# A change to a kernel

A Trainium2 kernel in Tile. Each change is traced through the code before it is run; then its result is given, and at the end why.

## The inputs

From the reference program:

~~~python
D_MODEL = 2048
BATCH = 1
SEQ = 256
DEPTH = 1
HEAD_DIM = 128
NORM_EPS = 1e-6
SB_HEADS = 8
SB_WIDTH = SB_HEADS * HEAD_DIM
SB_BLOCK = 128
CONV_WIDTH = 1024
CONV_KERNEL = 31
SGU_WIDTH = 1024
SGU_GROUPS = 8
SGU_CHUNK = 128
DIL_PATTERNS = ((128, 1), (512, 4), (2048, 16))
DIL_NGROUPS = 3
DIL_SLOTS = 8
DIL_WIDTH = DIL_SLOTS * HEAD_DIM
DIL_BLOCK = 128
N_BRANCH = 4
BRANCH_WIDTH = 1024
IN_SIZES = (SB_WIDTH, SB_WIDTH, SB_WIDTH, SB_WIDTH,
            CONV_WIDTH, CONV_WIDTH, CONV_WIDTH,
            SGU_WIDTH, SGU_WIDTH, SGU_WIDTH,
            DIL_NGROUPS * DIL_WIDTH, DIL_NGROUPS * DIL_WIDTH,
            DIL_WIDTH, DIL_WIDTH)
IN_WIDTH = 18432
kernel_name = "hybrid_sb_conv_sgu_dilated_block"
_first_inputs = setup_inputs
_narrow_inputs = setup_inputs
~~~

The reference program's inputs, by name, type and shape:

~~~text
x: float32 [1, 256, 2048]
norm_g: float32 [1, 2048]
w_in: float32 [1, 2048, 18432]
conv_w: float32 [1, 31, 1024]
conv_b: float32 [1, 1024]
conv_ln_g: float32 [1, 1024]
conv_ln_b: float32 [1, 1024]
sgu_ln_g: float32 [1, 1024]
sgu_ln_b: float32 [1, 1024]
sgu_w: float32 [1, 8, 128, 128]
sgu_b: float32 [1, 8, 128]
w_branch: float32 [1, 4, 1024, 2048]
w_gate: float32 [1, 2048, 8192]
b_gate: float32 [1, 8192]
w_out: float32 [1, 2048, 2048]
final_g: float32 [2048]
~~~

## The kernel

This version passes the check below. Parts that the changes do not touch are left out, as marked.

~~~python
from contextlib import ExitStack
import numpy as np
import concourse.bass as bass
import concourse.tile as tile
from concourse import mybir
from concourse._compat import with_exitstack
F32 = mybir.dt.float32
F32R = mybir.dt.float32r
AF = mybir.ActivationFunctionType
ALU = mybir.AluOpType
AX = mybir.AxisListType
P = 128
S = 256
D = 2048
KD = D // P
BW = 1024
KB = BW // P
NH = 8
TAPS = 31
EPS = 1e-6
SCALE = 128 ** -0.5
NEG = -1.0e30
SPLIT_AHEAD = 100
CONV_BEHIND = 100
OFF = dict(a_q=0, a_k=1024, a_v=2048, a_g=3072, b_a=4096, b_b=5120, b_g=6144,
           c_u=7168, c_v=8192, c_g=9216, d_q=10240, d_k=13312, d_v=16384, d_g=17408)
BRANCH = dict(a=0, b=1, c=2, d=3)
def weight_plan():
    plan = []
    for n in ("b_a", "b_b", "b_g", "a_q", "a_k", "a_g", "c_u", "c_g", "d_g", "d_q", "d_k"):
        plan += [("in", OFF[n] // P + i) for i in range(24 if n in ("d_q", "d_k") else 8)]
    for n in ("d_v", "a_v", "c_v"):
        plan += [("inN", OFF[n] // 512 + c, q) for c in range(2) for q in range(4)]
    plan += [("gateN", g, q) for g in range(16) for q in range(4)]
    plan += [("brN", b, c, q) for b in range(4) for c in range(4) for q in range(2)]
    plan += [("out", c, q) for c in range(4) for q in range(4)]
    return plan
C_ID, C_ONE, C_SEL, C_NEGM, C_TRI = 0, 128, 256, 272, 656
C_K = 272
C_N = 784
V_NG, V_CW, V_CB, V_LG, V_LB = 0, 16, 264, 272, 280
V_N = 288
@with_exitstack
def hybrid_block(ctx: ExitStack, tc, w, x, xT, vec, bg, cst, dmask, sgu_wT, sgu_lg, sgu_lb, sgu_b, final_g, out):
    nc = tc.nc
    V, A, T = nc.vector, nc.scalar, nc.tensor
    cp = ctx.enter_context(tc.tile_pool(name="cst", bufs=1))
    big = ctx.enter_context(tc.tile_pool(name="big", bufs=1))
    s_p = ctx.enter_context(tc.tile_pool(name="s", bufs=4))
    ph_p = ctx.enter_context(tc.tile_pool(name="ph", bufs=2))
    v_p = ctx.enter_context(tc.tile_pool(name="v", bufs=1))
    st_p = ctx.enter_context(tc.tile_pool(name="st", bufs=6))
    hi_p = ctx.enter_context(tc.tile_pool(name="hi", bufs=3))
    lo_p = ctx.enter_context(tc.tile_pool(name="lo", bufs=2))
    ev_p = ctx.enter_context(tc.tile_pool(name="ev", bufs=2))
    qk_p = ctx.enter_context(tc.tile_pool(name="qk", bufs=4))
    so_p = ctx.enter_context(tc.tile_pool(name="so", bufs=5))
    sm_p = ctx.enter_context(tc.tile_pool(name="sm", bufs=2))
    dr_p = ctx.enter_context(tc.tile_pool(name="dr", bufs=1, space=bass.MemoryType.DRAM))
    ps_x = ctx.enter_context(tc.tile_pool(name="psx", bufs=1, space=bass.MemoryType.PSUM))
    ps_n = ctx.enter_context(tc.tile_pool(name="psn", bufs=2, space=bass.MemoryType.PSUM))
    ps_t = ctx.enter_context(tc.tile_pool(name="pst", bufs=3, space=bass.MemoryType.PSUM))
    ps_s = ctx.enter_context(tc.tile_pool(name="pss", bufs=2, space=bass.MemoryType.PSUM))
    ctx.enter_context(tc.manual_schedule(engines={mybir.EngineType.PE}))
    index = {e: n for n, e in enumerate(weight_plan())}
    used = set()
    def load_weights(expect, pieces=1, between=None, again=False):
        assert again == (expect in used), expect
        used.add(expect)
        st = st_p.tile([P, 2048], F32, tag="st", name="st")
        n = 2048 // pieces
        for c in range(pieces):
            nc.sync.dma_start(st[:, c * n:(c + 1) * n], w[index[expect]][:, c * n:(c + 1) * n])
            if between is not None:
                between(c)
        return st
    def split(hi, lo, src):
        A.activation(hi, src, AF.Copy)
        V.tensor_sub(lo, src, hi.bitcast(F32))
    def new_hi():
        return hi_p.tile([P, 2048], F32R, tag="hi", name="hi")[:]
    def new_lo():
        return lo_p.tile([P, 2048], F32R, tag="lo", name="lo")[:]
    def split_tile(st):
        hi, lo = new_hi(), new_lo()
        with tc.high_priority(SPLIT_AHEAD):
            split(hi, lo, st[:])
        return hi, lo
    def next_weights(expect):
        return split_tile(load_weights(expect))
    pending = []
    def later(n, fn):
        pending.append([n, fn])
    def tick():
        due = []
        for e in list(pending):
            e[0] -= 1
            if e[0] <= 0:
                pending.remove(e)
                due.append(e[1])
        for fn in due:
            with tc.high_priority(SPLIT_AHEAD):
                fn()
    vec_sb = cp.tile([P, V_N], F32, name="vec_sb")
    nc.scalar.dma_start(vec_sb[:, 0:V_CW], vec[:, 0:V_CW])
    cst_sb = cp.tile([P, C_K], F32, name="cst_sb")
    warm = sm_p.tile([P, 2], F32, tag="rc", bufs=1, name="warm")
    nc.gpsimd.memset(warm[:], 1.0)
    A.activation(warm[:], warm[:], AF.Copy)
    ident = cst_sb[:, C_ID:C_ID + P]
    ones = cst_sb[:, C_ONE:C_ONE + P]
    def phase(name, dtype=F32):
        return ph_p.tile([P, 2048], dtype, tag="ph", name=name)
    def rsqrt(dst, src, n, shape):
        w = shape[1]
        sc = ev_p.tile([P, 2, w], F32, tag="rs" if w == S else f"rs{w}", bufs=1, name="rs")
        vp, sq = sc[:, 0, :], sc[:, 1, :]
        V.tensor_scalar(vp, src, 1.0 / n, EPS, op0=ALU.mult, op1=ALU.add)
        A.activation(sq, vp, AF.Sqrt)
        V.reciprocal(dst, sq)
        if shape[1] == 1:
            V.scalar_tensor_tensor(sq, dst, vp, dst, op0=ALU.mult, op1=ALU.mult)
        else:
            V.tensor_mul(sq, dst, dst)
            V.tensor_mul(sq, sq, vp)
        V.tensor_scalar(sq, sq, -0.5, 1.5, op0=ALU.mult, op1=ALU.add)
        V.tensor_mul(dst, dst, sq)
    xt = [phase(f"xt{i}")[:].rearrange("p (k t) -> p k t", k=KB) for i in range(2)]
    xuh = [s_p.tile([P, KB, S], F32R, tag="s", name=f"xuh{i}") for i in range(2)]
    xul = [s_p.tile([P, KB, S], F32R, tag="s", name=f"xul{i}") for i in range(2)]
    xhl = big.tile([P, KD, 2 * S], F32R, tag="xhl", name="xhl")
    rstd = sm_p.tile([P, S], F32, tag="mean", bufs=1, name="rstd")
    rstd_n = cp.tile([P, 2], F32, name="rstd_n")
    def load_x(k, n):
        nc.sync.dma_start(xt[k // 8][:, k % 8:k % 8 + n, :], xT[:, k:k + n, :])
    def norm_g(k):
        return vec_sb[:, V_NG + k:V_NG + k + 1]
    def split_x(k):
        h, l = xuh[k // 8][:, k % 8, :], xul[k // 8][:, k % 8, :]
        A.activation(h, xt[k // 8][:, k % 8, :], AF.Copy, scale=norm_g(k))
        V.scalar_tensor_tensor(l, xt[k // 8][:, k % 8, :], norm_g(k), h.bitcast(F32), op0=ALU.mult, op1=ALU.subtract)
    def make_h():
        nc.sync.dma_start(cst_sb[:], cst[:, 0:C_K])
        red, rd2 = (so_p.tile([P, 2, S], F32, tag="so", name=n) for n in ("red", "rd2"))
        for q in range(4):
            part = st_p.tile([P, 4, S], F32, tag="st", name="xsq")[:]
            A.activation(part, xt[q // 2][:, 4 * (q % 2):4 * (q % 2) + 4, :], AF.Square)
            V.tensor_reduce((red if q < 2 else rd2)[:, q % 2, :], part.rearrange("p k t -> p t k"), axis=AX.X, op=ALU.add)
        V.tensor_add(red[:], red[:], rd2[:])
        pst = ps_s.tile([P, 512], F32, tag="s", name="pst")
        psn = ps_s.tile([P, 512], F32, tag="s", name="psn")
        T.matmul(pst[:, :S], ones, red[:, 0, :], start=True, stop=False)
        T.matmul(pst[:, :S], ones, red[:, 1, :], start=False, stop=True)
        rsqrt(rstd[:], pst[:, :S], float(D), [P, S])
        for q in range(4):
            for k in range(4 * q, 4 * q + 4):
                xk = xt[k // 8][:, k % 8, :]
                V.scalar_tensor_tensor(xk, xk, norm_g(k), rstd[:], op0=ALU.mult, op1=ALU.mult)
            ks = slice(4 * q, 4 * q + 4)
            split(xhl[:, ks, 0:S], xhl[:, ks, S:2 * S], xt[q // 2][:, 4 * (q % 2):4 * (q % 2) + 4, :])
        for b in range(2):
            T.matmul(psn[:, b:b + 1], rstd[0:1, b * P:(b + 1) * P], ones[0:1, 0:1], start=True, stop=True)
        V.tensor_copy(rstd_n[:], psn[:, 0:2])
    def mm_t(ps, weights, rhs):
        hi, lo = weights
        for k in range(KD):
            o = k * P
            def full(start, stop):
                T.matmul(ps[:], hi[:, o:o + P], rhs[:, k, :], start=start, stop=stop)
            def half():
                T.matmul(ps[:, 0:S], lo[:, o:o + P], rhs[:, k, 0:S], start=False, stop=False)
            if k < KD - 1:
                full(k == 0, False)
                half()
            else:
                half()
                full(False, True)
    def ft(name, i):
        return ("in", OFF[name] // P + i)
    def proj_t(e0, e1, funcs=(None, None), n=0):
        dst = qk_p.tile([P, 2, S], F32, tag="qk", name="dst")
        for j, e in enumerate((e0, e1)):
            ps = ps_t.tile([P, 512], F32, tag="t", name="ps")
            mm_t(ps, next_weights(e), xhl)
            with tc.high_priority(SPLIT_AHEAD):
                bt = ev_p.tile([P, S], F32, tag="bt", name="bt")
                A.activation(bt[:], ps[:, S:2 * S], AF.Copy)
                V.tensor_add(dst[:, j, :], ps[:, 0:S], bt[:])
                if funcs[j] is not None:
                    A.activation(dst[:, j, :], dst[:, j, :], funcs[j])
            step((n + 1) // 2 if j == 0 else n // 2)
        tick()
        return dst
    def mm_n(ps, weights, k0, lh, first, last, tbs=(0, 1)):
        hi, lo = weights
        for kk in range(4):
            o = kk * 512
            for tb in tbs:
                st = first and kk == 0
                sp = last and kk == 3
                T.matmul(ps[tb][:], lh(k0 + kk, 0, tb), hi[:, o:o + 512], start=st, stop=False)
                T.matmul(ps[tb][:], lh(k0 + kk, 0, tb), lo[:, o:o + 512], start=False, stop=False)
                T.matmul(ps[tb][:], lh(k0 + kk, 1, tb), hi[:, o:o + 512], start=False, stop=sp)
    def n_banks(i, name):
        pool, tag = ((ps_n, "n"), (ps_t, "t"))[i % 2]
        return [pool.tile([P, 512], F32, tag=tag, name=name) for _ in range(2)]
    def xu_lh(k, part, tb):
        return (xul if part else xuh)[k // 8][:, k % 8, tb * P:(tb + 1) * P]
    def first_weights(q, expect):
        if q == 0:
            st = load_weights(expect, 4, lambda c: load_x(2 * c, 2) if c < 2 else None)
        elif q == 1:
            st = load_weights(expect, 2, lambda c: load_x(4 + 4 * c, 4))
        else:
            st = load_weights(expect, 1, lambda c: load_x(12, 4) if q == 2 else None)
        n = 512 if q == 0 else 1024
        hi, lo = new_hi(), new_lo()
        for o in range(0, 2048, n):
            for k in range(n // 512):
                split_x(4 * q + o // 512 + k)
            split(hi[:, o:o + n], lo[:, o:o + n], st[:, o:o + n])
        return hi, lo
    sx = {}
    def make_sx():
        def quarter(k0, t0, name):
            q = st_p.tile([P, KB, P], F32, tag="st", name=name)
            V.tensor_add(q[:], xhl[:, k0:k0 + KB, t0:t0 + P].bitcast(F32), xhl[:, k0:k0 + KB, S + t0:S + t0 + P].bitcast(F32))
            return q
        def put(name, src):
            t = s_p.tile([P, 2, KB, P], F32R, tag="s", name=name)
            split(t[:, 0], t[:, 1], src)
            sx[name] = t
# ... lines 233 to 244 left out
    def x_part(name):
        if name in ("a11", "a12", "a22"):
            k0, t0 = (0 if name == "a11" else KB), (P if name == "a22" else 0)
            return lambda k, part: xhl[:, k0 + k, part * S + t0:part * S + t0 + P]
        return lambda k, part: sx[name][:, part, k, :]
    def group(expect, sink, bias=None):
        def tile_of(c, h, j):
            e = expect(c, 2 * h + j)
            return load_weights(e, again=e in used)
        def half(ps, st, name, j, first, last):
            lh = x_part(name)
            hi, lo = split_tile(st)
            for kk in range(4):
                k, o = 4 * j + kk, kk * 512
                for i, (part, w_) in enumerate(((0, hi), (0, lo), (1, hi))):
                    T.matmul(ps[:], lh(k, part), w_[:, o:o + 512], start=first and j == kk == i == 0,
                             stop=last and j == 1 and kk == 3 and i == 2, skip_group_check=name not in ("a11", "s1", "a12"))
        def add_to(st, other):
            with tc.high_priority(SPLIT_AHEAD):
                V.tensor_add(st[:], st[:], other[:])
        def keep(ps, name):
            t = so_p.tile([P, 512], F32, tag="so", name=name)
            with tc.high_priority(SPLIT_AHEAD):
                A.activation(t[:], ps[:], AF.Copy)
            return t
        def done(tb, c, op, a, b, t):
            with tc.high_priority(SPLIT_AHEAD):
                if op is not None:
                    op(t[:], a[:], b[:])
                sink(tb, c, t, op is not None)
        X = ps_x.tile([P, 512], F32, tag="x", name="X")
# ... lines 276 to 283 left out
        Z = ps_n.tile([P, 512], F32, tag="n", name="Z")
# ... lines 285 to 307 left out
        Y = ps_n.tile([P, 512], F32, tag="n", name="Y")
# ... lines 309 to 319 left out
    queue = []
    def step(n=1):
        while n > 0 and queue:
            try:
                next(queue[0])
                n -= 1
            except StopIteration:
                queue.pop(0)
    g_dr = dr_p.tile([4, 2, P, D], F32, name="g_dr")
    y_dr = {b: dr_p.tile([P, KB, S], F32, name=f"y_dr_{b}") for b in BRANCH}
    m_dr = dr_p.tile([2, P, D], F32, name="m_dr")
    bgr = cp.tile([P, 512], F32R, name="bgr")
    sel = cp.tile([P, 16], F32R, name="sel")
    def gate_bias():
        b0 = so_p.tile([P, 512], F32, tag="so", name="b0")
        b1 = so_p.tile([P, 512], F32, tag="so", name="b1")
        nc.gpsimd.dma_start(b0[:], bg[0])
        nc.gpsimd.dma_start(b1[:], bg[1])
        V.tensor_add(b0[:], b0[:], b1[:])
        A.activation(sel[:], cst_sb[:, C_SEL:C_SEL + 16], AF.Copy)
        A.activation(bgr[:], b0[:], AF.Copy)
        V.tensor_sub(bgr[32:64, :], b0[32:64, :], bgr[32:64, :].bitcast(F32))
    def gate_group(b, cc):
        bi = BRANCH[b]
        def sink(tb, c, t, in_sbuf):
            g = t if in_sbuf else so_p.tile([P, 512], F32, tag="so", name="g")
            A.activation(g[:], t[:], AF.Sigmoid)
            o = (2 * cc + c) * 512
            nc.gpsimd.dma_start(g_dr[bi, tb, :, o:o + 512], g[:])
        return group(lambda c, q: ("gateN", bi * 4 + 2 * cc + c, q), sink, bias=bi * 2 + cc)
    def v_group(name, func):
        def sink(tb, c, t, in_sbuf):
            if name not in vs:
                vs[name] = new_v(name)
            A.activation(vs[name][:, tb, c * 512:(c + 1) * 512], t[:], func)
        return group(lambda c, q: ("inN", OFF[name] // 512 + c, q), sink)
    vs = {}
    def new_v(name):
        return v_p.tile([P, 2, BW], F32, tag="v", name=name)
    def put_y(b, h, n, src):
        nc.gpsimd.dma_start(y_dr[b][:, h:h + n, :], src)
    def branch(b, first=False, sink=None, n=0):
        bi = BRANCH[b]
        yf = st_p.tile([P, 2048], F32, tag="st", name="yf")
        nc.sync.dma_start(yf[:], y_dr[b][:].rearrange("p k t -> p (k t)"))
        yhl = [phase(n, F32R) for n in ("yh", "yl")]
        with tc.high_priority(SPLIT_AHEAD):
            split(yhl[0][:], yhl[1][:], yf[:])
        def y_lh(k, part, tb):
            o = k * S + tb * P
            return yhl[part][:, o:o + P]
        for c in range(4):
            psy = n_banks(1 if queue else c, "psy")
            for q in range(2):
                mm_n(psy, next_weights(("brN", bi, c, q)), 4 * q, y_lh, q == 0, q == 1)
                step(n)
            tick()
            o = c * 512
            for tb in range(2):
                g = so_p.tile([P, 512], F32, tag="so", name="gl")
                nc.gpsimd.dma_start(g[:], g_dr[bi, tb, :, o:o + 512])
                V.tensor_mul(g[:], psy[tb][:], g[:])
                if not first:
                    m = so_p.tile([P, 512], F32, tag="so", name="ml")
                    nc.gpsimd.dma_start(m[:], m_dr[tb, :, o:o + 512])
                    V.tensor_add(g[:], g[:], m[:])
                if sink is None:
                    nc.gpsimd.dma_start(m_dr[tb, :, o:o + 512], g[:])
                else:
                    sink(c, tb, g)
    vd = new_v("vd")
    for c in range(2):
        ps = n_banks(c, "psv")
        for q in range(4):
            e = ("inN", OFF["d_v"] // 512 + c, q)
            mm_n(ps, next_weights(e) if c else first_weights(q, e), 4 * q, xu_lh, q == 0, q == 3)
        if c == 0:
            make_h()
        for tb in range(2):
            A.activation(vd[:, tb, c * 512:(c + 1) * 512], ps[tb][:], AF.Copy, scale=rstd_n[:, tb:tb + 1])
    nc.gpsimd.dma_start(vec_sb[:, V_CW:], vec[:, V_CW:])
    gate_bias()
    glu = s_p.tile([P, KB, S], F32, tag="s", name="glu")
    cv = s_p.tile([P, KB, S], F32, tag="s", name="cv")
    taps = [(i, lag) for i in range(8) for lag in range(TAPS)]
    def conv(n):
        for _ in range(min(n, len(taps))):
            i, lag = taps.pop(0)
            t = V_CW + i * TAPS + TAPS - 1 - lag
            wc = vec_sb[:, t:t + 1]
            dst, src = cv[:, i, lag:S], glu[:, i, 0:S - lag]
            with tc.high_priority(-CONV_BEHIND):
                if lag == 0:
                    V.tensor_scalar(dst, src, wc, vec_sb[:, V_CB + i:V_CB + i + 1], op0=ALU.mult, op1=ALU.add)
                else:
                    V.scalar_tensor_tensor(dst, src, wc, dst, op0=ALU.mult, op1=ALU.add)
    for i in range(8):
        ab = proj_t(ft("b_a", i), ft("b_b", i), (None, AF.Sigmoid))
        V.tensor_mul(glu[:, i, :], ab[:, 0, :], ab[:, 1, :])
        conv(8)
    ph = [phase(f"ph_d{i}")[:] for i in range(2)]
    dmv, e0, pT = ph[0][:, 0:1152], ph[0][:, 1152:1536].rearrange("p (g t) -> p g t", g=3), ph[0][:, 1536:1920]
    e1 = ph[1][:, 0:768].rearrange("p (g t) -> p g t", g=3)
    nc.gpsimd.dma_start(dmv, dmask)
    def d_head(h, sg, n):
        sm = sm_p.tile([P, 16], F32, tag="sm", name="sm")
        def scores(g, qk, qs):
            s = ps_s.tile([P, 512], F32, tag="s", name="s")
            T.matmul(s[:, 0:P], qk[:, 0, 0:P], qk[:, 1, 0:P], start=True, stop=True)
            hi, lo = qs
            T.matmul(s[:, P:P + S], hi[:, 0, P:S], hi[:, 1, :], start=True, stop=False)
            T.matmul(s[:, P:P + S], hi[:, 0, P:S], lo[:, 1, :], start=False, stop=False)
            T.matmul(s[:, P:P + S], lo[:, 0, P:S], hi[:, 1, :], start=False, stop=True)
            V.tensor_tensor_reduce(e0[:, g, :], s[:, 0:P], dmv[:, g * P:(g + 1) * P], 1.0, -3.0e38,
                                   op0=ALU.add, op1=ALU.max, accum_out=sm[:, g:g + 1])
            V.tensor_tensor_reduce(e1[:, g, :], s[:, P:P + S], dmv[:, 384 + g * S:384 + (g + 1) * S], 1.0, -3.0e38,
                                   op0=ALU.add, op1=ALU.max, accum_out=sm[:, 3 + g:4 + g])
            if g == 2:
                softmax()
        def softmax():
            V.tensor_reduce(sm[:, 6:8], sm[:, 0:6].rearrange("p (b g) -> p b g", b=2), axis=AX.X, op=ALU.max)
            V.tensor_scalar(sm[:, 8:10], sm[:, 6:8], -SCALE, None, op0=ALU.mult)
            for b, e in enumerate((e0, e1)):
                A.activation(e, e, AF.Exp, bias=sm[:, 8 + b:9 + b], scale=SCALE, accum_out=sm[:, 10 + b:11 + b])
            V.reciprocal(sm[:, 12:14], sm[:, 10:12])
            for b, e in enumerate((e0, e1)):
                V.tensor_add(e[:, 0, :], e[:, 0, :], e[:, 1, :])
                V.tensor_add(e[:, 0, :], e[:, 0, :], e[:, 2, :])
                V.tensor_scalar(e[:, 0, :], e[:, 0, :], sm[:, 12 + b:13 + b], None, op0=ALU.mult)
            later(1, transpose)
        def transpose():
            pp = ps_s.tile([P, 512], F32, tag="s", name="pp")
            T.transpose(pp[:, 0:P], e0[:, 0, :], ident)
            T.transpose(pp[:, P:2 * P], e1[:, 0, 0:P], ident)
            T.transpose(pp[:, 2 * P:3 * P], e1[:, 0, P:S], ident)
            A.activation(pT, pp[:, 0:384], AF.Copy)
            later(1, values)
        def values():
            o = ps_s.tile([P, 512], F32, tag="s", name="o")
            T.matmul(o[:, 0:S], vd[:, 0, h * P:(h + 1) * P], pT[:, 0:S], start=True, stop=False)
            T.matmul(o[:, P:S], vd[:, 1, h * P:(h + 1) * P], pT[:, S:384], start=False, stop=True)
            V.tensor_mul(sg[:, h % 2, :], o[:, 0:S], sg[:, h % 2, :])
            if h % 2:
                put_y("d", h - 1, 2, sg[:])
        for g in range(3):
            qk = proj_t(ft("d_q", 8 * g + h), ft("d_k", 8 * g + h), n=n)
            conv(8)
            qs = [qk_p.tile([P, 2, S], F32R, tag=n, bufs=1, name=n) for n in ("qh", "ql")]
            with tc.high_priority(SPLIT_AHEAD):
                split(qs[0][:], qs[1][:], qk[:])
            later(1, lambda g=g, qk=qk, qs=qs: scores(g, qk, qs))
    def bc8(ap):
        return ap.unsqueeze(1).to_broadcast([P, KB, S])
    def chan_red(src):
        red = ev_p.tile([P, S], F32, tag="bt", name="red")
        V.tensor_reduce(red[:], src.rearrange("p c t -> p t c"), axis=AX.X, op=ALU.add)
        return red
    def chan_sum(red):
        ps = ps_s.tile([P, 512], F32, tag="s", name="pcs")
        T.matmul(ps[:, 0:S], ones, red[:], start=True, stop=True)
        return ps
    def conv_norm():
        red = chan_red(cv[:])
        later(1, lambda: conv_norm2(red))
    def conv_norm2(red):
        pm = chan_sum(red)
        mean = sm_p.tile([P, S], F32, tag="mean", bufs=1, name="mean")
        A.activation(mean[:], pm[:, 0:S], AF.Copy, scale=1.0 / BW)
        V.tensor_sub(cv[:], cv[:], bc8(mean[:]))
        csq = s_p.tile([P, KB, S], F32, tag="s", name="csq")
        A.activation(csq[:], cv[:], AF.Square)
        red = chan_red(csq[:])
        later(1, lambda: conv_norm3(red))
    def conv_norm3(red):
        pv = chan_sum(red)
        rs = sm_p.tile([P, S], F32, tag="mean", bufs=1, name="rs")
        rsqrt(rs[:], pv[:, 0:S], float(BW), [P, S])
        V.tensor_mul(cv[:], cv[:], bc8(rs[:]))
        for i in range(8):
            A.activation(cv[:, i, :], cv[:, i, :], AF.Silu, bias=vec_sb[:, V_LB + i:V_LB + i + 1],
                         scale=vec_sb[:, V_LG + i:V_LG + i + 1])
        put_y("b", 0, KB, cv[:])
        make_sx()
    for h0 in range(0, NH, 2):
        sg = proj_t(ft("d_g", h0), ft("d_g", h0 + 1), (AF.Silu, AF.Silu))
        conv(8)
        if h0 == 6:
            conv(len(taps))
            conv_norm()
            queue += [gate_group("d", 0), gate_group("d", 1), v_group("a_v", AF.Copy)]
        d_head(h0, sg, 0)
        d_head(h0 + 1, sg, 6 if h0 == 6 else 0)
    for i in range(0, 8, 2):
        bg = proj_t(ft("b_g", i), ft("b_g", i + 1), (AF.Silu, AF.Silu), n=6)
        cn = qk_p.tile([P, 2, S], F32, tag="qk", name="cn")
        nc.gpsimd.dma_start(cn[:], y_dr["b"][:, i:i + 2, :])
        V.tensor_mul(bg[:], bg[:], cn[:])
        put_y("b", i, 2, bg[:])
    while queue:
        step()
    queue += [gate_group(b, cc) for b in "ba" for cc in range(2)]
    branch("d", first=True, n=1)
    va = vs["a_v"]
    ph, pr = phase("ph_a")[:], phase("pr_a", F32R)[:]
    negm, tri = ph[:, 0:384], ph[:, 384:512]
    zm, sp = (ph[:, 512 + 768 * i:1280 + 768 * i].rearrange("p (j t) -> p j t", j=2) for i in range(2))
    sph, spl = (pr[:, 256 + 768 * i:1024 + 768 * i].rearrange("p (j t) -> p j t", j=2) for i in range(2))
    tri_r, ones_r = pr[:, 0:P], pr[:, P:2 * P]
    nc.gpsimd.dma_start(ph[:, 0:512], cst[:, C_NEGM:C_NEGM + 512])
    A.activation(tri_r, tri, AF.Copy)
    A.activation(ones_r, ones, AF.Copy)
    def a_pair(h0):
        sg = proj_t(ft("a_g", h0), ft("a_g", h0 + 1), (AF.Silu, AF.Silu), n=4)
        def scores(j, qk):
            z = ps_s.tile([P, 512], F32, tag="s", name="z")
            T.matmul(z[:, 0:S], qk[:, 1, 0:P], qk[:, 0, :], start=True, stop=True)
            T.matmul(z[:, S:384], qk[:, 1, P:S], qk[:, 0, P:S], start=True, stop=True)
            V.scalar_tensor_tensor(zm[:, j, :], z[:, 0:384], SCALE, negm, op0=ALU.mult, op1=ALU.add)
            if j:
                A.activation(sp, zm, AF.Abs)
                A.activation(sp, sp, AF.Exp, scale=-1.0)
                A.activation(sp, sp, AF.Ln, bias=1.0)
                V.scalar_tensor_tensor(sp, zm, 0.0, sp, op0=ALU.max, op1=ALU.add)
                split(sph, spl, sp)
                later(1, sums)
        def sums():
            for j in range(2):
                c = ps_s.tile([P, 512], F32, tag="s", name="cc")
                T.matmul(c[:, 0:384], tri_r, sph[:, j, :], start=True, stop=False)
                T.matmul(c[:, P:S], ones_r, sph[:, j, S:384], start=False, stop=False)
                T.matmul(c[:, P:S], ones_r, spl[:, j, S:384], start=False, stop=False)
                T.matmul(c[:, 0:384], tri_r, spl[:, j, :], start=False, stop=True)
                V.tensor_sub(zm[:, j, :], zm[:, j, :], c[:, 0:384])
            A.activation(zm, zm, AF.Exp)
            later(1, values)
        def values():
            o = ps_s.tile([P, 512], F32, tag="s", name="o")
            for j in range(2):
                h = h0 + j
                T.matmul(o[:, j * S:(j + 1) * S], va[:, 0, h * P:(h + 1) * P], zm[:, j, 0:S],
                         start=True, stop=False)
                T.matmul(o[:, j * S + P:(j + 1) * S], va[:, 1, h * P:(h + 1) * P], zm[:, j, S:384],
                         start=False, stop=True)
            V.tensor_mul(sg[:], o[:].rearrange("p (j t) -> p j t", j=2), sg[:])
            put_y("a", h0, 2, sg[:])
        for j in range(2):
            qk = proj_t(ft("a_q", h0 + j), ft("a_k", h0 + j), n=4)
            later(1, lambda j=j, qk=qk: scores(j, qk))
    for h0 in range(0, NH, 2):
        a_pair(h0)
    while queue:
        step()
        tick()
    while pending:
        tick()
    queue += [v_group("c_v", AF.Gelu_apprx_tanh), gate_group("c", 0), gate_group("c", 1)]
    branch("b", n=1)
    branch("a", n=1)
    swb = phase("swb")[:].rearrange("p (a h t) -> p a h t", a=2, h=NH)
    lgb = phase("lgb")[:].rearrange("p (a c) -> p a c", a=2)
    nc.gpsimd.dma_start(swb[:, 0], sgu_wT)
    nc.gpsimd.dma_start(swb[:, 1], sgu_b.unsqueeze(0).to_broadcast([P, NH, P]))
    nc.gpsimd.dma_start(lgb[:, 0], sgu_lg.to_broadcast([P, BW]))
    nc.gpsimd.dma_start(lgb[:, 1], sgu_lb.to_broadcast([P, BW]))
    nc.gpsimd.affine_select(swb[:, 0], swb[:, 0], pattern=[[0, NH], [1, P]], compare_op=ALU.is_ge, fill=0.0,
                            base=0, channel_multiplier=-1)
    vc = vs["c_v"]
    mv = sm_p.tile([P, 2, 2], F32, tag="mv", bufs=1, name="mv")
    bst = sm_p.tile([P, 2, 2, 6], F32, tag="bst", bufs=1, name="bst")
    rc = sm_p.tile([P, 2], F32, tag="rc", bufs=1, name="rc")
    for tb in range(2):
        for c in range(2):
            V.bn_stats(bst[:, tb, c, :], vc[:, tb, c * 512:(c + 1) * 512])
        V.bn_aggr(mv[:, tb, :], bst[:, tb, :, :])
    rsqrt(rc[:], mv[:, :, 1], 1.0, [P, 2])
    for tb in range(2):
        V.tensor_scalar(vc[:, tb, :], vc[:, tb, :], mv[:, tb, 0:1], rc[:, tb:tb + 1],
                        op0=ALU.subtract, op1=ALU.mult)
        V.tensor_mul(vc[:, tb, :], vc[:, tb, :], lgb[:, 0, :])
        V.tensor_add(vc[:, tb, :], vc[:, tb, :], lgb[:, 1, :])
    def c_mix(i, ug):
        pz = ps_s.tile([P, 512], F32, tag="s", name="pz")
        for tb in range(2):
            T.matmul(pz[:, tb * P:(tb + 1) * P], vc[:, tb, i * P:(i + 1) * P], swb[:, 0, i, :], start=True, stop=True)
        zt = ev_p.tile([P, 2, P], F32, tag="bt", name="zt")
        V.tensor_add(zt[:], pz[:, 0:S].rearrange("p (b t) -> p b t", b=2),
                     swb[:, 1, i, :].unsqueeze(1).to_broadcast([P, 2, P]))
        V.tensor_mul(ug[:, 0, :], ug[:, 0, :], zt[:].rearrange("p b t -> p (b t)"))
        V.tensor_mul(ug[:, 0, :], ug[:, 0, :], ug[:, 1, :])
        put_y("c", i, 1, ug[:, 0:1, :])
    for i in range(8):
        ug = proj_t(ft("c_u", i), ft("c_g", i), (AF.Gelu_apprx_tanh, AF.Silu), n=3 if i < 6 else 4)
        later(2 if i < 6 else 1, lambda i=i, ug=ug: c_mix(i, ug))
    while queue:
        step()
        tick()
    while pending:
        tick()
    mh = [s_p.tile([P, KB, S], F32R, tag="s", name=f"mh{i}") for i in range(2)]
    ml = [s_p.tile([P, KB, S], F32R, tag="s", name=f"ml{i}") for i in range(2)]
    held = {}
    def turn(c):
        for f0 in (0, 2):
            pt = ps_t.tile([P, 512], F32, tag="t", name="pt")
            for f in range(2):
                for tb in range(2):
                    o = f * S + tb * P
                    T.transpose(pt[:, o:o + P], held[c, tb][:, (f0 + f) * P:(f0 + f + 1) * P], ident)
            ks = slice(4 * (c % 2) + f0, 4 * (c % 2) + f0 + 2)
            src = pt[:].rearrange("p (f t) -> p f t", f=2)
            A.activation(mh[c // 2][:, ks, :], src, AF.Copy)
            V.tensor_sub(ml[c // 2][:, ks, :], src, mh[c // 2][:, ks, :].bitcast(F32))
    def sink_c(c, tb, g):
        held[c, tb] = g
        if tb and c:
            turn(c - 1)
    branch("c", sink=sink_c)
    fg = v_p.tile([P, D], F32, tag="v", name="fg")
    nc.gpsimd.dma_start(fg[:], final_g.to_broadcast([P, D]))
    r = [phase(f"r{i}") for i in range(2)]
    ss = sm_p.tile([P, 2, 4], F32, tag="ss", bufs=1, name="ss")
    def m_lh(k, part, tb):
        return (ml if part else mh)[k // 8][:, k % 8, tb * P:(tb + 1) * P]
    sq1 = sm_p.tile([P, 2], F32, tag="rc", bufs=1, name="sq1")
    A.activation(sq1[:], ones[:, 0:2], AF.Sqrt)
    wh = big.tile([P, 4, 2048], F32R, tag="xhl", name="wh")
    def finish(c, ps, tb):
        cs = slice(c * 512, (c + 1) * 512)
        xr = qk_p.tile([P, 512], F32, tag="qk", name="xr")
        nc.gpsimd.dma_start(xr[:], x[tb * P:(tb + 1) * P, cs])
        V.tensor_add(xr[:], ps[tb][:], xr[:])
        sq = ev_p.tile([P, 512], F32, tag="rs", bufs=1, name="sq")
        A.activation(sq[:], xr[:], AF.Square, accum_out=ss[:, tb, c:c + 1])
        V.tensor_mul(r[tb][:, cs], xr[:], fg[:, cs])
    def store(tb):
        sr = sm_p.tile([P, 1], F32, tag="sr", bufs=2, name="sr")
        V.tensor_reduce(sr[:], ss[:, tb, :], axis=AX.X, op=ALU.add)
        rf = sm_p.tile([P, 1], F32, tag="rf", bufs=2, name="rf")
        rsqrt(rf[:], sr[:], float(D), [P, 1])
        for c in range(4):
            cs = slice(c * 512, (c + 1) * 512)
            if c == 3:
                A.activation(r[tb][:, cs], r[tb][:, cs], AF.Copy, scale=rf[:])
            else:
                V.tensor_scalar(r[tb][:, cs], r[tb][:, cs], rf[:], None, op0=ALU.mult)
            (nc.scalar if c % 2 else nc.sync).dma_start(out[tb * P:(tb + 1) * P, cs], r[tb][:, cs])
    for c in range(3):
        ps = n_banks(c, "pso")
# ... lines 668 to 671 left out
        for tb in range(2):
# ... lines 673 to 675 left out
        st = load_weights(("out", 3, q))
        lo = new_lo() if q < 2 else new_hi()
# ... lines 678 to 680 left out
    ps = n_banks(1, "pso")
    for tb in range(2):
# ... lines 683 to 703 left out
    def col(a, n):
        return np.asarray(a).reshape(n, P).T
# ... lines 706 to 730 left out
def kernel(**inputs):
# ... lines 732 to 735 left out
    for name, a in _layouts(inputs).items():
        a = np.ascontiguousarray(a)
        arrays[f"in_{name}_dram"] = a
        args.append(nc.dram_tensor(f"in_{name}_dram", a.shape, mybir.dt.from_np(a.dtype), kind="ExternalInput").ap())
    args.append(nc.dram_tensor("out_0_dram", (S, D), F32, kind="ExternalOutput").ap())
# ... lines 741 to 745 left out
~~~

## The check

Each version is built for the chip and then run in the instruction-level simulator with its race detector on. The run must end, and the outputs must be finite and agree with the reference within bounds. A version can fail by a data race, a semaphore race, a deadlock, NaN or inf, wrong values, a read of memory that it has not written, or a refusal by the build. The simulator fills memory that was never written with NaN and refuses most reads of bytes that still belong to an earlier tile. Tile gives a tile its slot at its first write; tiles of one tag take their slots in the order in which the code first writes them, while other ready work may be reordered; a deadlock over slots is found when the kernel is built.

## Change 1, to the kernel above

~~~diff
--- before.py
+++ after.py
@@ -21,6 +21,7 @@
 SCALE = 128 ** -0.5
 NEG = -1.0e30
 SPLIT_AHEAD = 100
+CHAIN_AHEAD = 600
 CONV_BEHIND = 100
 OFF = dict(a_q=0, a_k=1024, a_v=2048, a_g=3072, b_a=4096, b_b=5120, b_g=6144,
            c_u=7168, c_v=8192, c_g=9216, d_q=10240, d_k=13312, d_v=16384, d_g=17408)
@@ -51,7 +52,7 @@
     v_p = ctx.enter_context(tc.tile_pool(name="v", bufs=1))
     st_p = ctx.enter_context(tc.tile_pool(name="st", bufs=6))
     hi_p = ctx.enter_context(tc.tile_pool(name="hi", bufs=3))
-    lo_p = ctx.enter_context(tc.tile_pool(name="lo", bufs=2))
+    lo_p = ctx.enter_context(tc.tile_pool(name="lo", bufs=3))
     ev_p = ctx.enter_context(tc.tile_pool(name="ev", bufs=2))
     qk_p = ctx.enter_context(tc.tile_pool(name="qk", bufs=4))
     so_p = ctx.enter_context(tc.tile_pool(name="so", bufs=5))
@@ -99,7 +100,7 @@
                 pending.remove(e)
                 due.append(e[1])
         for fn in due:
-            with tc.high_priority(SPLIT_AHEAD):
+            with tc.high_priority(CHAIN_AHEAD):
                 fn()
     vec_sb = cp.tile([P, V_N], F32, name="vec_sb")
     nc.scalar.dma_start(vec_sb[:, 0:V_CW], vec[:, 0:V_CW])
@@ -113,7 +114,8 @@
         return ph_p.tile([P, 2048], dtype, tag="ph", name=name)
     def rsqrt(dst, src, n, shape):
         w = shape[1]
-        sc = ev_p.tile([P, 2, w], F32, tag="rs" if w == S else f"rs{w}", bufs=1, name="rs")
+        sc = (so_p.tile([P, 2, w], F32, tag="so", name="rs") if w == S else
+              ev_p.tile([P, 2, w], F32, tag=f"rs{w}", bufs=1, name="rs"))
         vp, sq = sc[:, 0, :], sc[:, 1, :]
         V.tensor_scalar(vp, src, 1.0 / n, EPS, op0=ALU.mult, op1=ALU.add)
         A.activation(sq, vp, AF.Sqrt)
@@ -145,10 +147,11 @@
         for q in range(4):
             part = st_p.tile([P, 4, S], F32, tag="st", name="xsq")[:]
             A.activation(part, xt[q // 2][:, 4 * (q % 2):4 * (q % 2) + 4, :], AF.Square)
-            V.tensor_reduce((red if q < 2 else rd2)[:, q % 2, :], part.rearrange("p k t -> p t k"), axis=AX.X, op=ALU.add)
+            V.tensor_reduce((red if q < 2 else rd2)[:, q % 2, :], part.rearrange("p k t -> p t k"),
+                            axis=AX.X, op=ALU.add)
         V.tensor_add(red[:], red[:], rd2[:])
+        yield
         pst = ps_s.tile([P, 512], F32, tag="s", name="pst")
-        psn = ps_s.tile([P, 512], F32, tag="s", name="psn")
         T.matmul(pst[:, :S], ones, red[:, 0, :], start=True, stop=False)
         T.matmul(pst[:, :S], ones, red[:, 1, :], start=False, stop=True)
         rsqrt(rstd[:], pst[:, :S], float(D), [P, S])
@@ -158,9 +161,12 @@
                 V.scalar_tensor_tensor(xk, xk, norm_g(k), rstd[:], op0=ALU.mult, op1=ALU.mult)
             ks = slice(4 * q, 4 * q + 4)
             split(xhl[:, ks, 0:S], xhl[:, ks, S:2 * S], xt[q // 2][:, 4 * (q % 2):4 * (q % 2) + 4, :])
+        yield
+        psn = ps_s.tile([P, 512], F32, tag="s", name="psn")
         for b in range(2):
             T.matmul(psn[:, b:b + 1], rstd[0:1, b * P:(b + 1) * P], ones[0:1, 0:1], start=True, stop=True)
         V.tensor_copy(rstd_n[:], psn[:, 0:2])
+        yield
     def mm_t(ps, weights, rhs):
         hi, lo = weights
         for k in range(KD):
@@ -349,22 +355,26 @@
         return group(lambda c, q: ("gateN", bi * 4 + 2 * cc + c, q), sink, bias=bi * 2 + cc)
     def v_group(name, func):
         def sink(tb, c, t, in_sbuf):
-            if name not in vs:
-                vs[name] = new_v(name)
-            A.activation(vs[name][:, tb, c * 512:(c + 1) * 512], t[:], func)
+            g = t if in_sbuf else so_p.tile([P, 512], F32, tag="so", name="g")
+            if func is not None or not in_sbuf:
+                A.activation(g[:], t[:], func or AF.Copy)
+            nc.gpsimd.dma_start(v_dr[name][:, tb, c * 512:(c + 1) * 512], g[:])
         return group(lambda c, q: ("inN", OFF[name] // 512 + c, q), sink)
-    vs = {}
-    def new_v(name):
-        return v_p.tile([P, 2, BW], F32, tag="v", name=name)
+    v_dr = {n: dr_p.tile([P, 2, BW], F32, name=f"v_dr_{n}") for n in ("d_v", "a_v", "c_v")}
+    def load_v(name, h0):
+        v = v_p.tile([P, 2, 2 * P], F32, tag="v", name="v")
+        nc.gpsimd.dma_start(v[:], v_dr[name][:, :, h0 * P:(h0 + 2) * P])
+        return v
     def put_y(b, h, n, src):
         nc.gpsimd.dma_start(y_dr[b][:, h:h + n, :], src)
-    def branch(b, first=False, sink=None, n=0):
+    def branch(b, first=False, sink=None, n=0, ahead=3):
         bi = BRANCH[b]
         yf = st_p.tile([P, 2048], F32, tag="st", name="yf")
         nc.sync.dma_start(yf[:], y_dr[b][:].rearrange("p k t -> p (k t)"))
         yhl = [phase(n, F32R) for n in ("yh", "yl")]
         with tc.high_priority(SPLIT_AHEAD):
             split(yhl[0][:], yhl[1][:], yf[:])
+        step(ahead)
         def y_lh(k, part, tb):
             o = k * S + tb * P
             return yhl[part][:, o:o + P]
@@ -387,16 +397,20 @@
                     nc.gpsimd.dma_start(m_dr[tb, :, o:o + 512], g[:])
                 else:
                     sink(c, tb, g)
-    vd = new_v("vd")
+    psv = [n_banks(c, "psv") for c in range(2)]
+    for q in range(4):
+        mm_n(psv[0], first_weights(q, ("inN", OFF["d_v"] // 512, q)), 4 * q, xu_lh, q == 0, q == 3)
+    parts = make_h()
+    next(parts)
+    for q in range(4):
+        mm_n(psv[1], next_weights(("inN", OFF["d_v"] // 512 + 1, q)), 4 * q, xu_lh, q == 0, q == 3)
+        if q in (0, 2):
+            next(parts)
     for c in range(2):
-        ps = n_banks(c, "psv")
-        for q in range(4):
-            e = ("inN", OFF["d_v"] // 512 + c, q)
-            mm_n(ps, next_weights(e) if c else first_weights(q, e), 4 * q, xu_lh, q == 0, q == 3)
-        if c == 0:
-            make_h()
         for tb in range(2):
-            A.activation(vd[:, tb, c * 512:(c + 1) * 512], ps[tb][:], AF.Copy, scale=rstd_n[:, tb:tb + 1])
+            t = so_p.tile([P, 512], F32, tag="so", name="vd")
+            A.activation(t[:], psv[c][tb][:], AF.Copy, scale=rstd_n[:, tb:tb + 1])
+            nc.gpsimd.dma_start(v_dr["d_v"][:, tb, c * 512:(c + 1) * 512], t[:])
     nc.gpsimd.dma_start(vec_sb[:, V_CW:], vec[:, V_CW:])
     gate_bias()
     glu = s_p.tile([P, KB, S], F32, tag="s", name="glu")
@@ -421,15 +435,13 @@
     dmv, e0, pT = ph[0][:, 0:1152], ph[0][:, 1152:1536].rearrange("p (g t) -> p g t", g=3), ph[0][:, 1536:1920]
     e1 = ph[1][:, 0:768].rearrange("p (g t) -> p g t", g=3)
     nc.gpsimd.dma_start(dmv, dmask)
-    def d_head(h, sg, n):
+    def d_head(h, sg, vd, n):
+        h2 = h % 2
         sm = sm_p.tile([P, 16], F32, tag="sm", name="sm")
-        def scores(g, qk, qs):
+        def scores(g, qk):
             s = ps_s.tile([P, 512], F32, tag="s", name="s")
             T.matmul(s[:, 0:P], qk[:, 0, 0:P], qk[:, 1, 0:P], start=True, stop=True)
-            hi, lo = qs
-            T.matmul(s[:, P:P + S], hi[:, 0, P:S], hi[:, 1, :], start=True, stop=False)
-            T.matmul(s[:, P:P + S], hi[:, 0, P:S], lo[:, 1, :], start=False, stop=False)
-            T.matmul(s[:, P:P + S], lo[:, 0, P:S], hi[:, 1, :], start=False, stop=True)
+            T.matmul(s[:, P:P + S], qk[:, 0, P:S], qk[:, 1, :], start=True, stop=True)
             V.tensor_tensor_reduce(e0[:, g, :], s[:, 0:P], dmv[:, g * P:(g + 1) * P], 1.0, -3.0e38,
                                    op0=ALU.add, op1=ALU.max, accum_out=sm[:, g:g + 1])
             V.tensor_tensor_reduce(e1[:, g, :], s[:, P:P + S], dmv[:, 384 + g * S:384 + (g + 1) * S], 1.0, -3.0e38,
@@ -446,7 +458,7 @@
                 V.tensor_add(e[:, 0, :], e[:, 0, :], e[:, 1, :])
                 V.tensor_add(e[:, 0, :], e[:, 0, :], e[:, 2, :])
                 V.tensor_scalar(e[:, 0, :], e[:, 0, :], sm[:, 12 + b:13 + b], None, op0=ALU.mult)
-            later(1, transpose)
+            later(2, transpose)
         def transpose():
             pp = ps_s.tile([P, 512], F32, tag="s", name="pp")
             T.transpose(pp[:, 0:P], e0[:, 0, :], ident)
@@ -456,18 +468,15 @@
             later(1, values)
         def values():
             o = ps_s.tile([P, 512], F32, tag="s", name="o")
-            T.matmul(o[:, 0:S], vd[:, 0, h * P:(h + 1) * P], pT[:, 0:S], start=True, stop=False)
-            T.matmul(o[:, P:S], vd[:, 1, h * P:(h + 1) * P], pT[:, S:384], start=False, stop=True)
+            T.matmul(o[:, 0:S], vd[:, 0, h2 * P:(h2 + 1) * P], pT[:, 0:S], start=True, stop=False)
+            T.matmul(o[:, P:S], vd[:, 1, h2 * P:(h2 + 1) * P], pT[:, S:384], start=False, stop=True)
             V.tensor_mul(sg[:, h % 2, :], o[:, 0:S], sg[:, h % 2, :])
             if h % 2:
                 put_y("d", h - 1, 2, sg[:])
         for g in range(3):
             qk = proj_t(ft("d_q", 8 * g + h), ft("d_k", 8 * g + h), n=n)
             conv(8)
-            qs = [qk_p.tile([P, 2, S], F32R, tag=n, bufs=1, name=n) for n in ("qh", "ql")]
-            with tc.high_priority(SPLIT_AHEAD):
-                split(qs[0][:], qs[1][:], qk[:])
-            later(1, lambda g=g, qk=qk, qs=qs: scores(g, qk, qs))
+            later(1, lambda g=g, qk=qk: scores(g, qk))
     def bc8(ap):
         return ap.unsqueeze(1).to_broadcast([P, KB, S])
     def chan_red(src):
@@ -507,19 +516,19 @@
             conv(len(taps))
             conv_norm()
             queue += [gate_group("d", 0), gate_group("d", 1), v_group("a_v", AF.Copy)]
-        d_head(h0, sg, 0)
-        d_head(h0 + 1, sg, 6 if h0 == 6 else 0)
+        vd = load_v("d_v", h0)
+        d_head(h0, sg, vd, 0)
+        d_head(h0 + 1, sg, vd, 6 if h0 == 6 else 0)
     for i in range(0, 8, 2):
         bg = proj_t(ft("b_g", i), ft("b_g", i + 1), (AF.Silu, AF.Silu), n=6)
         cn = qk_p.tile([P, 2, S], F32, tag="qk", name="cn")
         nc.gpsimd.dma_start(cn[:], y_dr["b"][:, i:i + 2, :])
         V.tensor_mul(bg[:], bg[:], cn[:])
         put_y("b", i, 2, bg[:])
-    while queue:
+    while len(queue) > 1:
         step()
     queue += [gate_group(b, cc) for b in "ba" for cc in range(2)]
     branch("d", first=True, n=1)
-    va = vs["a_v"]
     ph, pr = phase("ph_a")[:], phase("pr_a", F32R)[:]
     negm, tri = ph[:, 0:384], ph[:, 384:512]
     zm, sp = (ph[:, 512 + 768 * i:1280 + 768 * i].rearrange("p (j t) -> p j t", j=2) for i in range(2))
@@ -529,7 +538,8 @@
     A.activation(tri_r, tri, AF.Copy)
     A.activation(ones_r, ones, AF.Copy)
     def a_pair(h0):
-        sg = proj_t(ft("a_g", h0), ft("a_g", h0 + 1), (AF.Silu, AF.Silu), n=4)
+        sg = proj_t(ft("a_g", h0), ft("a_g", h0 + 1), (AF.Silu, AF.Silu), n=3)
+        va = load_v("a_v", h0)
         def scores(j, qk):
             z = ps_s.tile([P, 512], F32, tag="s", name="z")
             T.matmul(z[:, 0:S], qk[:, 1, 0:P], qk[:, 0, :], start=True, stop=True)
@@ -555,7 +565,7 @@
         def values():
             o = ps_s.tile([P, 512], F32, tag="s", name="o")
             for j in range(2):
-                h = h0 + j
+                h = j
                 T.matmul(o[:, j * S:(j + 1) * S], va[:, 0, h * P:(h + 1) * P], zm[:, j, 0:S],
                          start=True, stop=False)
                 T.matmul(o[:, j * S + P:(j + 1) * S], va[:, 1, h * P:(h + 1) * P], zm[:, j, S:384],
@@ -563,15 +573,15 @@
             V.tensor_mul(sg[:], o[:].rearrange("p (j t) -> p j t", j=2), sg[:])
             put_y("a", h0, 2, sg[:])
         for j in range(2):
-            qk = proj_t(ft("a_q", h0 + j), ft("a_k", h0 + j), n=4)
+            qk = proj_t(ft("a_q", h0 + j), ft("a_k", h0 + j), n=3)
             later(1, lambda j=j, qk=qk: scores(j, qk))
     for h0 in range(0, NH, 2):
         a_pair(h0)
+    while pending:
+        step(3)
+        tick()
     while queue:
         step()
-        tick()
-    while pending:
-        tick()
     queue += [v_group("c_v", AF.Gelu_apprx_tanh), gate_group("c", 0), gate_group("c", 1)]
     branch("b", n=1)
     branch("a", n=1)
@@ -583,7 +593,8 @@
     nc.gpsimd.dma_start(lgb[:, 1], sgu_lb.to_broadcast([P, BW]))
     nc.gpsimd.affine_select(swb[:, 0], swb[:, 0], pattern=[[0, NH], [1, P]], compare_op=ALU.is_ge, fill=0.0,
                             base=0, channel_multiplier=-1)
-    vc = vs["c_v"]
+    vc = st_p.tile([P, 2, BW], F32, tag="st", name="vc")
+    nc.gpsimd.dma_start(vc[:], v_dr["c_v"][:])
     mv = sm_p.tile([P, 2, 2], F32, tag="mv", bufs=1, name="mv")
     bst = sm_p.tile([P, 2, 2, 6], F32, tag="bst", bufs=1, name="bst")
     rc = sm_p.tile([P, 2], F32, tag="rc", bufs=1, name="rc")
@@ -597,10 +608,12 @@
                         op0=ALU.subtract, op1=ALU.mult)
         V.tensor_mul(vc[:, tb, :], vc[:, tb, :], lgb[:, 0, :])
         V.tensor_add(vc[:, tb, :], vc[:, tb, :], lgb[:, 1, :])
-    def c_mix(i, ug):
+    nc.gpsimd.dma_start(v_dr["c_v"][:], vc[:])
+    def c_mix(i, ug, vc):
+        i2 = i % 2
         pz = ps_s.tile([P, 512], F32, tag="s", name="pz")
         for tb in range(2):
-            T.matmul(pz[:, tb * P:(tb + 1) * P], vc[:, tb, i * P:(i + 1) * P], swb[:, 0, i, :], start=True, stop=True)
+            T.matmul(pz[:, tb * P:(tb + 1) * P], vc[:, tb, i2 * P:(i2 + 1) * P], swb[:, 0, i, :], start=True, stop=True)
         zt = ev_p.tile([P, 2, P], F32, tag="bt", name="zt")
         V.tensor_add(zt[:], pz[:, 0:S].rearrange("p (b t) -> p b t", b=2),
                      swb[:, 1, i, :].unsqueeze(1).to_broadcast([P, 2, P]))
@@ -608,12 +621,12 @@
         V.tensor_mul(ug[:, 0, :], ug[:, 0, :], ug[:, 1, :])
         put_y("c", i, 1, ug[:, 0:1, :])
     for i in range(8):
-        ug = proj_t(ft("c_u", i), ft("c_g", i), (AF.Gelu_apprx_tanh, AF.Silu), n=3 if i < 6 else 4)
-        later(2 if i < 6 else 1, lambda i=i, ug=ug: c_mix(i, ug))
-    while queue:
-        step()
-        tick()
+        ug = proj_t(ft("c_u", i), ft("c_g", i), (AF.Gelu_apprx_tanh, AF.Silu), n=1 if i < 4 else 2)
+        if i % 2 == 0:
+            vc = load_v("c_v", i)
+        later(2, lambda i=i, ug=ug, vc=vc: c_mix(i, ug, vc))
     while pending:
+        step(2)
         tick()
     mh = [s_p.tile([P, KB, S], F32R, tag="s", name=f"mh{i}") for i in range(2)]
     ml = [s_p.tile([P, KB, S], F32R, tag="s", name=f"ml{i}") for i in range(2)]
@@ -633,8 +646,8 @@
         held[c, tb] = g
         if tb and c:
             turn(c - 1)
-    branch("c", sink=sink_c)
-    fg = v_p.tile([P, D], F32, tag="v", name="fg")
+    branch("c", sink=sink_c, ahead=20)
+    fg = st_p.tile([P, D], F32, tag="st", name="fg")
     nc.gpsimd.dma_start(fg[:], final_g.to_broadcast([P, D]))
     r = [phase(f"r{i}") for i in range(2)]
     ss = sm_p.tile([P, 2, 4], F32, tag="ss", bufs=1, name="ss")
@@ -648,7 +661,7 @@
         xr = qk_p.tile([P, 512], F32, tag="qk", name="xr")
         nc.gpsimd.dma_start(xr[:], x[tb * P:(tb + 1) * P, cs])
         V.tensor_add(xr[:], ps[tb][:], xr[:])
-        sq = ev_p.tile([P, 512], F32, tag="rs", bufs=1, name="sq")
+        sq = so_p.tile([P, 512], F32, tag="so", name="sq")
         A.activation(sq[:], xr[:], AF.Square, accum_out=ss[:, tb, c:c + 1])
         V.tensor_mul(r[tb][:, cs], xr[:], fg[:, cs])
     def store(tb):
~~~

### Trace

1. The hunks in order, without judgement:
- `CHAIN_AHEAD = 600` becomes the priority of functions run by `tick`.
- `lo_p` goes from 2 to 3 buffers.
- The 256-wide `rsqrt` scratch moves to tag "so".
- `make_h` becomes a generator with three yields, and `psn` moves later.
- `v_group` writes DRAM `v_dr`; `load_v` reads back [128, 2, 256] into tag "v".
- `branch` gains `step(ahead)`.
- The opening projection holds two `psv` pairs.
- `d_head` scores use plain F32, and `transpose` is queued with `later(2, ...)`.
- The a part uses `n=3` and `load_v`.
- The c part uses tag "st" for `vc`, writes it back, and reloads it per pair.
- `fg` moves to "st", and `sq` to "so".

2. SBUF growth per partition: `lo` +8 KiB; "v" 8 to 2 KiB; "rs" in `ev_p` −2 KiB; `qh` and `ql` −4 KiB. Net −4 KiB, so space does not tighten. In PSUM, `psv` takes two banks of `ps_n` and two of the three in `ps_t`; pools total 1+2+3+2 = 8 banks, as before.

3. Does `make_h` complete? `next(parts)` runs before the second loop, at q=0 and at q=2: three calls, three yields. The first ends after `red`, the second after `xhl`, the third after `V.tensor_copy(rstd_n[:], psn[:, 0:2])`. The eviction reads `rstd_n` afterwards. `xuh` and `xul` were filled by `split_x` before `xt` is scaled in place. The third call closes this.

4. Are `v_dr` bytes written before `load_v`? For d_v, the four evictions and their DMAs precede every head. For a_v, `while len(queue) > 1` pops the last gate group and takes one step of a_v, because `step` does not count a StopIteration. Then follow 3 + 8 steps in `branch("d")` and 2 + 1 in the first a_g projection: 15 in all. Seven products of two tiles suggest 14 yields, but the yields of `group` are left out; the printed count is consistent with completion.

5. For c_v, 22 steps precede the load of `vc`. The c loop gives 4×1 + 4×2 = 12, the pending drain a few more, and `ahead=20` the rest before `turn` first writes `mh` over the "s" slots. The write-back to `v_dr["c_v"]` precedes each pair's reload in code, and Tile tracks that dependency.

6. Can "v" with one buffer deadlock? `load_v("d_v", 2)` is coded after the d_g projection, while head 1's `values` still needs the old tile. The DMA must await that matmul, which stands before head 2's `values` on TensorE. Nothing before head 1's `values` needs the new tile. No cycle.

7. Do four "qk" slots survive the later release of `sg`? Call the tick of the next d_g A, then B, C, D for head 2's three projections. At the write of the third `dst`, before D, the live tiles are the old `sg`, the new `sg`, the second `dst` and the third. The first was released by `scores` in C. Four fit exactly.

8. Does `later(2, transpose)` keep `e0` and `e1` intact? These are single regions of `ph[0]` and `ph[1]`, shared by all heads. The trace for head 0 into head 1:
- Head 0, g=2 queues `scores(2)` at count 1.
- Head 1, g=0 `proj_t` ends in a tick: `scores(2)` and `softmax` of head 0 run, leaving probabilities in `e0[:, 0, :]` and `e1[:, 0, :]`; transpose is queued at 2. The loop then queues head 1's `scores(0)` at 1.
- Head 1, g=1 tick: transpose goes 2→1 and is not due; `scores(0)` goes 1→0 and runs. It executes `V.tensor_tensor_reduce(e0[:, g, :], ...)` with g=0, and likewise for `e1`.
- Head 1, g=2 tick: transpose goes 1→0 and reads `T.transpose(pp[:, 0:P], e0[:, 0, :], ident)`.

So head 0's transpose reads head 1's raw masked scores, not head 0's probabilities. Before the change, transpose had count 1 and stood ahead of `scores(0)` in `pending`, so it ran first. Tile orders these accesses as coded, so this is no race; it enforces the wrong content.

9. Does it affect every head? After odd head 1, the next tick is that of d_g, with no `scores` queued behind it. Transpose becomes due in the same tick as head 2's `scores(0)` and stands earlier in the list. Odd heads are intact, and head 7 drains through the b_g ticks. Heads 0, 2, 4 and 6 are corrupted on every schedule.

10. Are the results merely wrong, or non-finite? The overwritten elements are `s + dmv`. The contents of `dmask` are made in `_layouts`, which is left out; the only printed masking constant is `NEG = -1.0e30`, while `-3.0e38` seeds the maximum. A masked dilated pattern needs an additive value large enough for `Exp` to vanish. With −1e30, `pT` carries magnitudes near 1e30, the value products too, and `put_y` stores them. The gates do not bound them, and no norm precedes the output projection.

In `finish`, `A.activation(sq[:], xr[:], AF.Square, ...)` squares magnitudes near 1e30, beyond fp32, giving inf. In `rsqrt`, `vp` is inf, its root inf and the reciprocal 0; `scalar_tensor_tensor(sq, dst, vp, dst, ...)` forms 0 × inf = NaN, which scales the output rows.

11. Remaining places: `scores` with F32 `qk` writes two closed groups at disjoint columns of one bank, which is sound since neither accumulates after the other starts; the Trainium skill says a first matmul clears bits and not data. In the last phase `sq` in "so" has the same 2 KiB size as its tag.

12. Forecast: the version should build and run to the end, but the even dilated heads use raw masked scores as weights on every schedule. With a mask near −1e30 the final square overflows and NaN reaches the outputs; a much smaller mask would leave finite wrong values instead. The former is more likely.

Verdict before the run: it produces NaN or inf (chance of passing: 3 in 100).

### Result

The version produced NaN or inf.

~~~text
NonfiniteError: dt.float32@xr_10725_set:[[512, 128], [1, 512]]_acted has 65024 nonfinite elements, 99.21875%
~~~

## Trying a fix

Step 8 found it. The message names the `xr` tile of `finish`: 65024 of its 65536 elements, 127 rows of 512; the finite row is likely one without masked scores. Transposes of even heads must precede the next head's `scores(0)`; odd heads may keep their two ticks (step 9).

~~~diff
--- before.py
+++ after.py
@@ -459,5 +459,5 @@
                 V.tensor_add(e[:, 0, :], e[:, 0, :], e[:, 2, :])
                 V.tensor_scalar(e[:, 0, :], e[:, 0, :], sm[:, 12 + b:13 + b], None, op0=ALU.mult)
-            later(2, transpose)
+            later(1 + h2, transpose)
         def transpose():
             pp = ps_s.tile([P, 512], F32, tag="s", name="pp")
~~~

For even heads the transpose becomes due in the same tick as the next head's `scores(0)` and stands before it in `pending`; odd heads keep the order that already built and ran. Values of even heads come one tick sooner, so no slot is held longer and SBUF stays the same. A bounds failure in work that the large values hid, or an incomplete `a_v` group whose yields are left out, is the remaining risk. A pass is likely. Chance of passing: 90 in 100.

The patched version passed the check.

The patched version passed. That supports the reordered even heads as the cure; it was not run on a chip. The patch gives up the second tick for heads 0, 2, 4 and 6 and keeps it for odd heads. A second pair of `e0` and `e1` regions, for which `ph[1]` has free columns from 768 on, would let even heads keep it too.

## Why change 1 failed

The rule is in the code: `tick` runs due entries in the order of `pending`, and Tile keeps accesses to the same bytes of one tile as coded, so a deferred reader of the shared `e0` and `e1` must come due in an earlier tick than the next head's `scores(0)`, or in the same tick and ahead of it in `pending`. Before the change, `later(1, transpose)` put that of even heads in the same tick and ahead. A chip would compute the same wrong weights (not run).

The trace in hindsight. Step 8 decided it, with step 9's limit to even heads, which holds on recount. Step 4 is false on its own count: it says `while len(queue) > 1` "pops the last gate group and takes one step of a_v", yet before that loop head 7 gives 18 steps and the b_g projections 24. These 42 cover three groups of its supposed 14 yields, so the loop would not run; the yields of `group` are left out. Step 10 guessed that `dmask` holds `NEG`; the message supports a large magnitude but does not show the mask. The reported tile is `xr`, so the message does not show the NaN that step 10 derives in `rsqrt`. The pass of the patched version, which changes only when `transpose` comes due, bears out steps 8 and 9.

To carry over. When a change lengthens a deferred call's delay, replay the pending list tick by tick and check whether any later writer of the same bytes, here the next head's, now comes before the delayed reader. Tile orders conflicting accesses to one tile as coded, so such a fault within one tile shows as wrong content rather than a race.
